# A change to a kernel

A Trainium2 kernel in Tile. Each change is traced through the code before it is run; then its result is given, and at the end why.

## The inputs

From the reference program:

~~~python
D_MODEL = 1024
BATCH = 1
SEQ = 128
DEPTH = 1
DEC_BATCH = 1
DEC_SEQ = 1024
PAST_LEN = 128
GRID_W = 64
H_A = 4
DK_A = 128
DV_A = 128
D_A = H_A * DV_A
CONV_K = 5
CHUNK_A = 64
H_B = 4
DK_B = 64
DV_B = 128
D_B = H_B * DV_B
CHUNK_B = 128
ROPE_BASE = 10000.0
D_MIX = D_A + D_B
D_IN = 3 * D_A + D_A + 2 * H_A + 2 * H_A + 2 * H_B * DK_B + D_B + D_B
D_FF = 4 * D_MODEL
ALPHA = (2.0 * DEPTH) ** 0.25
BETA_DN = (8.0 * DEPTH) ** -0.25
kernel_name = "hybrid_deltanet_retention_dit_step"
_first_inputs = setup_inputs
_narrow_inputs = setup_inputs
~~~

The reference program's inputs, by name, type and shape:

~~~text
x_prompt: float32 [1, 128, 1024]
x_sample: float32 [1, 1024, 1024]
c: float32 [1, 1024]
state_delta: float32 [1, 1, 2, 4, 128, 128]
state_ret: float32 [1, 1, 2, 4, 64, 128]
c_ctx: float32 [1024]
w_mod: float32 [1, 1024, 6144]
b_mod: float32 [1, 6144]
w_in: float32 [1, 1024, 3600]
conv_w: float32 [1, 5, 1536]
a_log: float32 [1, 2, 4]
dt_bias: float32 [1, 2, 4]
norm_a_w: float32 [1, 128]
gn_w: float32 [1, 512]
gn_b: float32 [1, 512]
w_o: float32 [1, 1024, 1024]
ln1_w: float32 [1, 1024]
ln1_b: float32 [1, 1024]
w_ff1: float32 [1, 1024, 4096]
b_ff1: float32 [1, 4096]
w_ff2: float32 [1, 4096, 1024]
b_ff2: float32 [1, 1024]
ln2_w: float32 [1, 1024]
ln2_b: float32 [1, 1024]
~~~

## The kernel

This version passes the check below. Parts that the changes do not touch are left out, as marked.

~~~python
from contextlib import ExitStack
import numpy as np
import concourse.bass as bass
import concourse.tile as tile
from concourse import mybir
from concourse._compat import with_exitstack
F32 = mybir.dt.float32
F32R = mybir.dt.float32r
AF = mybir.ActivationFunctionType
ALU = mybir.AluOpType
PSUM = bass.MemoryType.PSUM
DRAM = bass.MemoryType.DRAM
AX = mybir.AxisListType
D = 1024
NT = 1152
NCH = 9
DFF = 4096
ALPHA = 2.0 ** 0.25
FIN = "F0 S0 F1 F2 N0 H0^2500 F3 S2^150 S1^400 S3^150 N1 N2 F4^400 F5 H2^50 N3^150 F6 S4^6000 E3 F7 B6 F8 N4^1000 S5^6000 N5^6000 E1 E5^2500 B7 N6^150 N7^400 E6^150 E4^400 B8^50 E7^50 H8^150"
EB = 512
STA = "x0^150 x4^1000 m2 x1^1000 x5^150 x3^50 x2^400 x6^1000 m0^50 l1 x7^50 l0^50 l2^50 x8 l3^150 l4 m3 l5 m1^1000 g01 g00 l7^1000 l6^400 l8 g02 g03 g10 g21 g12^2500 g22^2500 g11^150 g20^1000 g14^400 g13^150 g23 g06^400 g27 g17 g05^2500 g24^6000 g26^50 g15^2500 g25^150 g04 g07^50 g16^150"
RET = "V2 K0 Q0^150 Z0 V0 S0 O0 V1^400 S1^2500 D^150 N0^150 T0 O1^1000 M1 Q1 N1^2500 T1 K1 Z1^50 M2^1000 M3^50 S2 M0^50 O2^2500 V3^150 N2 S3 T2 O3^1000 N3^1000 T3^50"
DEL = "P0 i0 v0^1000 P1^50 m0^2500 G1 i1 G5 v1^150 b0 s0 P2 G6 b1^50 n0 t0^6000 m1 i2^150 v2 s1 P3 i3 n1 b2^1000 t1^2500 m2 G7 v3 s2^50 G0^150 G4 b3^2500 G2 m3 W^1000 n2 t2^150 s3^400 G3^50 n3^400 O^150 R0 t3^50 R1^1000 R2 R3 R4 R5"
OPS = "L0 M0 L1^1000 L2^400 L3^1000 M1 A0^400 A1 M2 B0^150 A2 L4^400 B1 M3 C0 M4 A3 L5 L6^50 B2 C1 M5 L7 L8 A4 M6 B3 C3 M7 C2 A5 B4 A6^400 B5 A7 M8 C4 C5 B6"
FFS = "F11 F01 A8 B7 B8^2500 F12 F02 C7 F21 C6^150 C8^6000 F22"
NEG = -1.0e30
C_ID, C_TF, C_TB, C_ONE, C_MASK, C_DR, C_XI, C_ZETA, C_GAM, C_SEL, C_AB, C_END = (
    0, 128, 256, 384, 512, 768, 1280, 1792, 1800, 1804, 1806, 1822,
)
def shape_constants():
    i = np.arange(128)
    pack = np.zeros((128, C_END), np.float64)
    pack[:, C_ID:C_ID + 128] = np.eye(128)
    pack[:, C_TF:C_TF + 128] = i[:, None] <= i[None, :]
    pack[:, C_TB:C_TB + 128] = i[:, None] >= i[None, :]
    pack[:, C_ONE:C_ONE + 128] = 1.0
    pack[:, C_MASK:C_MASK + 128] = np.where(i[:, None] <= i[None, :], 0.0, NEG)
    pack[:, C_MASK + 128:C_MASK + 256] = np.where(i[:, None] >= i[None, :], 0.0, NEG)
    lg = np.log1p(-np.exp2(np.float32(-5.0) - np.arange(4, dtype=np.float32))).astype(np.float32).astype(np.float64)
    for h in range(4):
        lf, lb = lg[h], lg[3 - h]
        d = i[None, :] - i[:, None]
        m = np.where(d >= 0, np.exp(lf * np.maximum(d, 0)), 0.0)
        m = m + np.where(d <= 0, np.exp(lb * np.maximum(-d, 0)), 0.0)
        pack[:, C_DR + h * 128:C_DR + (h + 1) * 128] = 0.125 * m
        pack[:64, C_XI + h * 128:C_XI + (h + 1) * 128] = 0.125 * np.exp(lf * (i[None, :] + 1.0))
        pack[64:, C_XI + h * 128:C_XI + (h + 1) * 128] = 0.125 * np.exp(lb * (128.0 - i[None, :]))
        pack[:, C_ZETA + 2 * h] = np.exp(lf * (127.0 - i))
        pack[:, C_ZETA + 2 * h + 1] = np.exp(lb * i)
        pack[:64, C_GAM + h] = np.exp(lf * 128.0)
        pack[64:, C_GAM + h] = np.exp(lb * 128.0)
    for g in range(4):
        for c in range(2):
            pack[32 * g + c, C_SEL + c] = 1.0
        for c in range(16):
            pack[32 * g + c, C_AB + c] = 1.0
    t = np.arange(1024)
    inv = (10000.0 ** (-np.arange(16, dtype=np.float32) / np.float32(16))).astype(np.float32)
    ang = np.concatenate(
        [(t // 64).astype(np.float32)[:, None] * inv, (t % 64).astype(np.float32)[:, None] * inv], -1
    ).astype(np.float32).astype(np.float64)
    cos, sin = np.cos(ang).T, np.sin(ang).T
    rope = np.zeros((128, 2, 1024))
    for b in range(4):
        rope[32 * b:32 * b + 32, 0] = cos
        rope[32 * b:32 * b + 32, 1] = sin if b % 2 else -sin
    return pack.astype(np.float32), rope.reshape(128, 2048).astype(np.float32)
@with_exitstack
def layer_kernel(ctx: ExitStack, tc: tile.TileContext, A, O):
    nc = tc.nc
    V, S, G, T = nc.vector, nc.scalar, nc.gpsimd, nc.tensor
    def dma(out, in_):
        nc.sync.dma_start(out=out, in_=in_)
    xp, xs = A["x_prompt"][0], A["x_sample"][0]
    yp, ys = O[0][0], O[1][0]
    w_mod, w_in, w_o = A["w_mod"][0], A["w_in"][0], A["w_o"][0]
    w_ff1, w_ff2 = A["w_ff1"][0], A["w_ff2"][0]
    sdelta, sret = A["state_delta"][0, 0], A["state_ret"][0, 0]
    nsd, nsr = O[2][0, 0], O[3][0, 0]
    cpack, crope = A["c_pack"], A["c_rope"]
    def xrow(t):
        return xp if t == 0 else xs[(t - 1) * 128:t * 128]
    def yrow(t):
        return yp if t == 0 else ys[(t - 1) * 128:t * 128]
    cpool = ctx.enter_context(tc.tile_pool(name="cpool", bufs=1))
    dram = ctx.enter_context(tc.tile_pool(name="dram", bufs=1, space=DRAM))
    hpool = ctx.enter_context(tc.tile_pool(name="hpool", bufs=1))
    wpool = ctx.enter_context(tc.tile_pool(name="wpool", bufs=1))
    psum = ctx.enter_context(tc.tile_pool(name="psum", bufs=1, space=PSUM))
    banks = dict(mm=2, s=3, c0=1, c1=1, co=1)
    turns = dict(mm=["mm"], s=["s"])
    def pt(tag):
        return psum.tile([128, 512], F32, tag=tag, name=tag, bufs=banks[tag])
    def pmm():
        turns["mm"].append(turns["mm"].pop(0))
        return pt(turns["mm"][-1])
    def pss():
        turns["s"].append(turns["s"].pop(0))
        return pt(turns["s"][-1])
    GD = dram.tile([4, 1024], F32, name="GD")
    GR = dram.tile([72, 128], F32, name="GR")
    OT = dram.tile([1024, NT], F32, name="OT")
    GT = dram.tile([1024, NT], F32, name="GT")
    X1 = dram.tile([NT, 1024], F32, name="X1")
    ident = cpool.tile([128, 128], F32, name="ident")
    dma(ident, cpack[:, C_ID:C_ID + 128])
    sel = cpool.tile([128, 2], F32, name="sel")
    dma(sel, cpack[:, C_SEL:C_SEL + 2])
    vec1 = cpool.tile([128, 73], F32, name="vec1")
    vec2 = cpool.tile([128, 92], F32, name="vec2")
    modT = cpool.tile([128, 48, 2], F32, name="modT")
    ex = cpool.tile([128, 2, 9], F32, name="ex")
    one = cpool.tile([128, 1], F32, name="one")
    G.memset(one, 1.0)
    G.memset(ex[:, 0, :], -0.5)
    G.memset(ex[:, 1, :], 0.5)
    beta, ngc, egc, ekd, egl = (
        cpool.tile([128, 9, 8], F32, name=n) for n in ("beta", "ngc", "egc", "ekd", "egl")
    )
    def pool(name, side="left"):
        p = tc.tile_pool(name=name, bufs=1, side=side, reuse_waits="tile")
        e = ExitStack()
        p = e.enter_context(p)
        return p, e.close
    def sb(pool, shape, tag, bufs=1, dt=F32):
        return pool.tile(shape, dt, tag=tag, name=tag, bufs=bufs)
    def rsqrt(pool, out, in_, n):
        G.tensor_tensor(out=out, in0=in_, in1=ex[:, 0, 0:n], op=ALU.pow)
    def split(pool_hi, pool_lo, src):
        S.copy(out=pool_hi, in_=src)
        V.tensor_tensor(out=pool_lo, in0=src, in1=pool_hi.bitcast(F32), op=ALU.subtract)
    def load_split(hi, lo, raw, src):
        dma(raw, src)
        split(hi, lo, raw)
    def w_tiles():
        return (
            sb(wpool, [128, 4, 128], "wh", 4, F32R), sb(wpool, [128, 4, 128], "wl", 4, F32R),
            sb(wpool, [128, 4, 128], "wr", 2),
        )
    def load_w(src):
        w = []
        for k in (0, 4):
            hi, lo, raw = w_tiles()
            load_split(hi, lo, raw, src[128 * k:128 * k + 512].rearrange("(k p) c -> p k c", p=128))
            w.append((hi, lo))
        return w
    hH, hL = [None] * 3, [None] * 3
    def new_h():
        for c in range(3):
            hH[c] = sb(hpool, [128, 8, 384], f"hH{c}", 1, F32R)
            hL[c] = sb(hpool, [128, 8, 384], f"hL{c}", 1, F32R)
    def dense(w, c):
        p = pmm()
        for k in range(8):
            hi, lo = w[k // 4]
            for a, (x, y) in enumerate(((hi, hH), (hi, hL), (lo, hH))):
                T.matmul(
                    p[:, 0:384], x[:, k % 4, :], y[c][:, k, :],
                    start=(k == 0 and a == 0), stop=(k == 7 and a == 2),
                )
        return p
    def mod_raw_mm(pool, tag, bufs, e0, n, pp, w):
        p = pp()
        for c0 in range(0, n, w):
            for i in range(2):
                raw = sb(pool, [128, 4, w], tag, bufs)
                src = w_mod[512 * i:512 * i + 512, e0 + c0:e0 + c0 + w]
                dma(raw, src.rearrange("(k p) c -> p k c", p=128))
                for q in range(4):
                    T.matmul(
                        p[32 * q:32 * q + 32, c0:c0 + w], cs[:, 4 * i + q, :], raw[:, q, :], start=(i == 0), stop=(i == 1),
                        tile_position=(0, 32 * q),
                    )
        return p
    def mod_block(pool, tag, bufs, e0, n, spool, stag, sbufs, pp=pss, pq=pss, w=512):
        p = mod_raw_mm(pool, tag, bufs, e0, n, pp, w)
        part = sb(spool, [128, n], stag, sbufs)
        S.copy(out=part, in_=p[:, 0:n])
        q = pq()
        if e0 // 1024 in (2, 5):
            T.matmul(q[0:2, 0:n], sel, part, start=True, stop=True)
            brow = sb(spool, [128, n], stag, sbufs)[0:2]
            dma(brow, A["b_mod"][0:1, e0:e0 + n].to_broadcast([2, n]))
            V.tensor_tensor(out=brow, in0=q[0:2, 0:n], in1=brow, op=ALU.add)
            v = 0 if e0 // 1024 == 2 else 2
            dma(GD[v:v + 2, e0 % 1024:e0 % 1024 + n], brow)
        else:
            m = n // 128
            for j in range(m):
                T.matmul(q[:, 2 * j:2 * j + 2], part[:, 128 * j:128 * j + 128], sel, start=True, stop=True)
            e = e0 // 128
            V.tensor_tensor(
                out=modT[:, e:e + m, :], in0=q[:, 0:2 * m].rearrange("p (a b) -> p a b", b=2),
                in1=vec1[:, 16 + e:16 + e + m, None].to_broadcast([128, m, 2]), op=ALU.add,
            )
            if e0 // 1024 in (1, 4):
                V.tensor_scalar(out=modT[:, e:e + m, :], in0=modT[:, e:e + m, :], scalar1=1.0, scalar2=None, op0=ALU.add)
    def stats(pool, x, n, eps):
        h = n // 512
        st = sb(pool, [128, 2, 6], "lnst", 2)
        for j in range(h):
            V.bn_stats(out=st[:, j, :], in_=x[:, 512 * j:512 * j + 512])
        mv = sb(pool, [128, 4], "lnmv", 4)
        V.bn_aggr(out=mv[:, 0:2], in_=st[:, 0:h, :])
        V.tensor_scalar(out=mv[:, 2:3], in0=mv[:, 0:1], scalar1=-1.0, scalar2=None, op0=ALU.mult)
        V.tensor_scalar(out=mv[:, 1:2], in0=mv[:, 1:2], scalar1=eps, scalar2=None, op0=ALU.add)
        rsqrt(pool, mv[:, 3:4], mv[:, 1:2], 1)
        return mv
    def act_normalise(pool, out, x, mv):
        G.tensor_tensor(out=mv[:, 2:3], in0=mv[:, 2:3], in1=mv[:, 3:4], op=ALU.mult)
        S.activation(out=out, in_=x, func=AF.Identity, scale=mv[:, 3:4], bias=mv[:, 2:3])
    fin = {}
    def act_stats(pool, x, n, eps):
        if "trash" not in fin:
            fin["trash"] = flat(sb(hpool, [128, 8, 384], "hH0", 1))[:, 0:n]
        mv = sb(pool, [128, 4], "lnmv", 4)
        S.activation(out=x, in_=x, func=AF.Identity, accum_out=mv[:, 0:1])
        S.mul(out=mv[:, 2:3], in_=mv[:, 0:1], mul=-1.0 / n)
        S.activation(out=fin["trash"], in_=x, func=AF.Square, bias=mv[:, 2:3], accum_out=mv[:, 1:2])
        V.tensor_scalar(out=mv[:, 1:2], in0=mv[:, 1:2], scalar1=1.0 / n, scalar2=eps, op0=ALU.mult, op1=ALU.add)
        rsqrt(pool, mv[:, 3:4], mv[:, 1:2], 1)
        return mv
    def run(order, stages):
        for step in order.split():
            name, _, ahead = step.partition("^")
            if ahead:
                tc.cur_priority -= int(ahead)
            stages[name[0]](int(name[1:] or 0))
            if ahead:
                tc.cur_priority += int(ahead)
    new_h()
    de, close_de = pool("da", "right")
    cs = sb(de, [128, 8, 32], "cs")
    G.memset(cs, 0.0)
    with tc.tile_pool(name="start", bufs=1) as st:
        xts = {}
        def x_load(t):
            xts[t] = sb(st, [128, 1024], "x", 9)
            dma(xts[t], xrow(t))
        r1 = sb(st, [73, 128], "r1")
        dma(r1[0:8], A["c_ctx"].rearrange("(a b) -> a b", b=128))
        dma(r1[8:16], A["c"][0].rearrange("(a b) -> a b", b=128))
        dma(r1[16:64], A["b_mod"][0].rearrange("(a b) -> a b", b=128))
        dma(r1[64:68], A["gn_w"][0].rearrange("(a b) -> a b", b=128))
        dma(r1[68:72], A["gn_b"][0].rearrange("(a b) -> a b", b=128))
        dma(r1[72:73], A["norm_a_w"])
        r2 = sb(st, [92, 128], "r2")
        dma(r2[0:60], A["conv_w"][0].rearrange("t (a b) -> (t a) b", b=128))
        dma(r2[60:92], A["b_ff1"][0].rearrange("(a b) -> a b", b=128))
        p = pss()
        T.transpose(p[:, 0:73], r1, ident[0:73, 0:73])
        V.tensor_copy(out=vec1, in_=p[:, 0:73])
        p = pss()
        T.transpose(p[:, 0:92], r2, ident[0:92, 0:92])
        V.tensor_copy(out=vec2, in_=p[:, 0:92])
        S.activation(out=cs[:, :, 0], in_=vec1[:, 0:8], func=AF.Silu)
        S.activation(out=cs[:, :, 1], in_=vec1[:, 8:16], func=AF.Silu)
        turns["s"] = ["s", "s", "s", "mm", "mm"]
        def mod_early(e):
            mod_block(
                st, "wm", 4, EB * e, EB, st, "part", 2, lambda: pt(("co", "c1")[EB * e // 1024]), lambda: pt("c0")
            )
        def ln_x(t):
            act_normalise(st, xts[t], xts[t], stats(st, xts[t], 1024, 1e-6))
        def modulate_x(i):
            c, k = divmod(i, 10)
            p = pss()
            for j in range(3):
                T.transpose(p[:, 128 * j:128 * j + 128], xts[3 * c + j][:, 128 * k:128 * k + 128], ident)
            tmp = sb(st, [128, 384], "tmp", 3)
            for lo_, hi_, m in [(0, 128, 0), (128, 384, 1)] if c == 0 else [(0, 384, 1)]:
                S.activation(
                    out=hH[c][:, k, lo_:hi_], in_=p[:, lo_:hi_], func=AF.Identity,
                    scale=modT[:, 8 + k, m:m + 1], bias=modT[:, k, m:m + 1],
                )
                if c < 2:
                    V.tensor_scalar(
                        out=tmp[:, lo_:hi_], in0=p[:, lo_:hi_], scalar1=modT[:, 8 + k, m:m + 1],
                        scalar2=modT[:, k, m:m + 1], op0=ALU.mult, op1=ALU.add,
                    )
                else:
                    S.activation(
                        out=tmp[:, lo_:hi_], in_=p[:, lo_:hi_], func=AF.Identity,
                        scale=modT[:, 8 + k, m:m + 1], bias=modT[:, k, m:m + 1],
                    )
            (G if k % 2 else V).tensor_tensor(
                out=hL[c][:, k, :], in0=tmp, in1=hH[c][:, k, :].bitcast(F32), op=ALU.subtract
            )
        run(STA, dict(m=mod_early, l=ln_x, g=modulate_x, x=x_load))
    turns["s"] = ["s"]
    def flat(t, n=NT):
        return t.rearrange("p a b -> p (a b)")
    def decay():
        with tc.tile_pool(name="ab", bufs=1, side="right", reuse_waits="tile") as rp:
            selab = sb(rp, [128, 16], "selab")
            dma(selab, cpack[:, C_AB:C_AB + 16])
            wr = sb(rp, [128, 8, 32], "abr")
            G.memset(wr, 0.0)
            dma(wr[:, :, 0:16], w_in[:, 2048:2064].rearrange("(k p) c -> p k c", p=128))
            ab = sb(rp, [128, 9, 16], "ab")
            q = pt("c1")
            for c in range(3):
                p = pmm()
                for i in range(2):
                    for a, y in enumerate((hH, hL)):
                        for g_ in range(4):
                            T.matmul(
                                p[32 * g_:32 * g_ + 32, 0:384], wr[:, 4 * i + g_, :], y[c][:, 4 * i + g_, :].bitcast(F32),
                                start=(i == a == 0), stop=(i == a == 1), tile_position=(0, 32 * g_),
                            )
                part = sb(rp, [128, 384], "part", 2)
                S.copy(out=part, in_=p[:, 0:384])
                for j in range(3):
                    n = 3 * c + j
                    T.matmul(q[:, 16 * n:16 * n + 16], part[:, 128 * j:128 * j + 128], selab, start=True, stop=True)
            V.tensor_copy(out=ab, in_=q[:, 0:144].rearrange("p (a b) -> p a b", b=16))
            dtb = sb(rp, [128, 8], "dtb")
            dma(dtb, A["dt_bias"].rearrange("z d h -> z (d h)").to_broadcast([128, 8]))
            na = sb(rp, [128, 8], "na")
            dma(na, A["a_log"].rearrange("z d h -> z (d h)").to_broadcast([128, 8]))
            S.activation(out=na, in_=na, func=AF.Exp)
            t1 = sb(rp, [128, 9, 8], "t1")
            t2 = sb(rp, [128, 9, 8], "t2")
            g = sb(rp, [128, 9, 8], "g")
            gcs = sb(rp, [128, 9, 8], "gcs")
            V.tensor_tensor(out=t1, in0=ab[:, :, 0:8], in1=dtb[:, None, :].to_broadcast([128, 9, 8]), op=ALU.add)
            S.activation(out=t2, in_=t1, func=AF.Abs)
            S.activation(out=t2, in_=t2, func=AF.Exp, scale=-1.0)
            S.activation(out=beta, in_=ab[:, :, 8:16], func=AF.Exp, scale=-1.0)
            S.activation(out=t2, in_=t2, func=AF.Ln, bias=1.0)
            V.scalar_tensor_tensor(out=g, in0=t1, scalar=0.0, in1=t2, op0=ALU.max, op1=ALU.add)
            V.scalar_tensor_tensor(
                out=g, in0=g, scalar=-1.0, in1=na[:, None, :].to_broadcast([128, 9, 8]), op0=ALU.mult, op1=ALU.mult
            )
            V.tensor_scalar(out=beta, in0=beta, scalar1=1.0, scalar2=None, op0=ALU.add)
            V.reciprocal(out=beta, in_=beta)
            tri = sb(rp, [128, 3, 128], "tri")
            dma(tri.rearrange("p a b -> p (a b)"), cpack[:, C_TF:C_TF + 384])
            p = pss()
            for d in range(2):
                T.matmul(p[:, 36 * d:36 * d + 36], tri[:, d, :], g[:, :, 4 * d:4 * d + 4], start=True, stop=True)
            T.matmul(p[:, 72:144], tri[:, 2, :], flat(g), start=True, stop=True)
            for d in range(2):
                V.tensor_copy(
                    out=gcs[:, :, 4 * d:4 * d + 4], in_=p[:, 36 * d:36 * d + 36].rearrange("p (a b) -> p a b", b=4)
                )
            S.activation(out=egc, in_=gcs, func=AF.Exp)
            V.tensor_scalar(out=ngc, in0=gcs, scalar1=-1.0, scalar2=None, op0=ALU.mult)
            S.activation(out=egl, in_=p[:, 72:144].rearrange("p (a b) -> p a b", b=8), func=AF.Exp)
            V.tensor_tensor(out=ekd, in0=p[:, 72:144].rearrange("p (a b) -> p a b", b=8), in1=gcs, op=ALU.subtract)
            S.activation(out=ekd, in_=ekd, func=AF.Exp)
            p = pss()
            T.transpose(p[0:72, 0:128], flat(gcs), ident)
            gct = sb(rp, [72, 128], "gct")
            S.copy(out=gct, in_=p[0:72, 0:128])
            dma(GR, gct)
    with tc.tile_pool(name="ret", bufs=1) as rp:
        cosin = sb(rp, [128, 2, 1024], "cosin")
        dma(cosin.rearrange("p a b -> p (a b)"), crope)
        dret = sb(rp, [128, 4, 128], "dret")
        dma(dret.rearrange("p a b -> p (a b)"), cpack[:, C_DR:C_DR + 512])
        xi = sb(rp, [128, 4, 128], "xi")
        dma(xi.rearrange("p a b -> p (a b)"), cpack[:, C_XI:C_XI + 512])
        zg = sb(rp, [128, 12], "zg")
        dma(zg, cpack[:, C_ZETA:C_ZETA + 12])
        def proj(col, dst):
            w = load_w(w_in[:, col:col + 128])
            for c in range(3):
                p = dense(w, c)
                S.copy(out=flat(dst)[:, 384 * c:384 * c + 384], in_=p[:, 0:384])
        def rope(t):
            sw = sb(rp, [128, 1024], "sw", 1)
            for b in range(4):
                dma(sw[32 * b:32 * b + 32], flat(t)[32 * (b ^ 1):32 * (b ^ 1) + 32, 128:])
            G.tensor_tensor(out=sw, in0=sw, in1=cosin[:, 1, :], op=ALU.mult)
            V.tensor_tensor(out=flat(t)[:, 128:], in0=flat(t)[:, 128:], in1=cosin[:, 0, :], op=ALU.mult)
            V.tensor_tensor(out=flat(t)[:, 128:], in0=flat(t)[:, 128:], in1=sw, op=ALU.add)
        rs = {}
        def r_keys(pr):
            kT = sb(rp, [128, 9, 128], "kT")
            proj(2320 + 128 * pr, kT)
            rope(kT)
            rs["k", pr] = kT
        def r_queries(pr):
            qT = sb(rp, [128, 9, 128], "qT")
            proj(2064 + 128 * pr, qT)
            rope(qT)
            rs["q", pr] = qT
        def r_decayed(pr):
            kT = rs["k", pr]
            kz = sb(rp, [128, 9, 4, 64], "kz")
            for n0 in (0, 4, 8):
                m = min(4, 9 - n0)
                p = pss()
                for j in range(m):
                    T.transpose(p[:, 128 * j:128 * j + 128], kT[:, n0 + j, :], ident)
                for j in range(m):
                    V.tensor_tensor(
# ... lines 399 to 406 left out
        def r_mod(h):
            for eb in (4 + 2 * h, 5 + 2 * h):
                mod_block(rp, "wm", 2, 512 * eb, 512, rp, "part", 2, lambda: pt("co"), lambda: pt("c0"), 256)
        def r_values(h):
            vT = sb(rp, [128, 9, 128], "vT", 1)
            proj(2576 + 128 * h, vT)
            vt = sb(rp, [128, 9, 128], "vt", 2)
            for n0 in (0, 4, 8):
                m = min(4, 9 - n0)
                p = pss()
                for j in range(m):
                    T.transpose(p[:, 128 * j:128 * j + 128], vT[:, n0 + j, :], ident)
                S.copy(out=flat(vt)[:, 128 * n0:128 * (n0 + m)], in_=p[:, 0:128 * m])
            rs["v", h] = vt
        def r_states(h):
# ... lines 422 to 431 left out
            for n0 in (0, 1, 5):
                m = 1 if n0 == 0 else 4
                p = pss()
                for j in range(m):
                    T.matmul(
# ... lines 437 to 463 left out
        def r_out(h):
# ... lines 465 to 469 left out
            for n0 in (0, 4, 8):
                m = min(4, 9 - n0)
                p = pss()
                for j in range(m):
                    T.matmul(
# ... lines 475 to 481 left out
                )
                p = pss()
                for j in range(m):
                    n = n0 + j
# ... lines 486 to 511 left out
        def r_store(h):
            o = rs["o", h]
            for n0 in (0, 4, 8):
                m = min(4, 9 - n0)
                p = pss()
                for j in range(m):
                    T.transpose(p[:, 128 * j:128 * j + 128], o[:, n0 + j, :], ident)
                oe = sb(rp, [128, 512], "oe", 2)
                S.activation(
                    out=oe[:, 0:128 * m], in_=p[:, 0:128 * m], func=AF.Identity,
                    scale=vec1[:, 64 + h:65 + h], bias=vec1[:, 68 + h:69 + h],
                )
                dma(OT[512 + 128 * h:640 + 128 * h, 128 * n0:128 * (n0 + m)], oe[:, 0:128 * m])
        run(RET, dict(
            K=r_keys, Q=r_queries, Z=r_decayed, M=r_mod, V=r_values, S=r_states, O=r_out, N=r_norm, T=r_store,
            D=lambda i: decay(),
# ... lines 528 to 531 left out
    maskfb = sb(db, [128, 2, 128], "maskfb")
    dma(maskfb.rearrange("p a b -> p (a b)"), cpack[:, C_MASK:C_MASK + 256])
    st = {}
    def off(n):
        return 128 * n + (4 if n else 0)
    def project(h):
        qk = sb(dp if h % 2 else de, [128, 2, 1156], f"qk{h % 2}", 1)
        vy = sb(de, [128, 1156], "vy", 1)
        for i, ct in enumerate((4 + h, h, 8 + h)):
# ... lines 541 to 551 left out
            y = qk[:, i, :] if i < 2 else vy
            S.activation(out=y, in_=raw[:, 2:1158], func=AF.Copy, scale=vec2[:, 24 + ct:25 + ct])
            for tap in (0, 1, 3, 4):
                V.scalar_tensor_tensor(
                    out=y, in0=raw[:, tap:tap + 1156], scalar=vec2[:, 12 * tap + ct:12 * tap + ct + 1],
                    in1=y, op0=ALU.mult, op1=ALU.add,
                )
            S.activation(out=y, in_=y, func=AF.Silu)
            if i < 2:
                if i == 0:
                    ss = sb(dp, [128, 2, 9], "ss", 2)
                for n0 in (0, 4, 8):
                    m = min(4, 9 - n0)
                    p = pss()
                    for j in range(m):
                        o_ = off(n0 + j)
                        T.transpose(p[:, 128 * j:128 * j + 128], y[:, o_:o_ + 128], ident)
                    for j in range(m):
                        pj = p[:, 128 * j:128 * j + 128]
                        S.activation(out=pj, in_=pj, func=AF.Square, accum_out=ss[:, i, n0 + j:n0 + j + 1])
            if i == 0:
                sc = sb(dp, [128, 3, 9], "sc", 2)
# ... lines 574 to 584 left out
                )
        st[h] = dict(qk=qk, vy=vy, ss=ss, sc=sc, cc=cc)
    def intra(h):
        q_ = st[h]
        qk, cc = q_["qk"], q_["cc"]
        UP = sb(dp if h % 2 else db, [128, 18, 2, 128], f"UP{h % 2}", 1)
        for g3 in range(3):
# ... lines 592 to 600 left out
            for j in range(3):
                n = 3 * g3 + j
                for d in range(2):
                    S.activation(
                        out=gr[:, j, d, :], in_=gr[:, j, d, :], func=AF.Exp,
                        bias=ngc[:, n, 4 * d + h:4 * d + h + 1],
                    )
                p = pss()
                T.matmul(
                    p[:, 0:256], qk[:, 0, off(n):off(n) + 128], qk[:, :, off(n):off(n) + 128], start=True, stop=True
# ... lines 611 to 618 left out
    def invert(h):
        UP = st[h]["UP"]
        D1 = dram.tile([2, 4, 9, 32, 32], F32, tag="D1", name="D1", bufs=2)
        D2 = dram.tile([2, 36, 1024], F32, tag="D2", name="D2", bufs=2)
        N = sb(db, [128, 32, 32], "invA", 1)[0:100]
        R = sb(db, [128, 32, 32], "invB", 1)[0:100]
# ... lines 625 to 634 left out
        V.tensor_copy(out=N[64:100], in_=R[64:100].rearrange("p j i -> p i j"))
        V.tensor_scalar(out=R, in0=N, scalar1=-1.0, scalar2=None, op0=ALU.mult)
# ... lines 637 to 645 left out
        V.tensor_copy(out=N[64:100], in_=R[64:100].rearrange("p j i -> p i j"))
# ... lines 647 to 654 left out
    def merge(h):
        UP = st[h]["UP"]
        XT = flat(sb(db, [128, 32, 32], "invA", 1))[:, 0:864].rearrange("p (n i) -> p n i", i=96)
        G.memset(XT[0:32, :, 32:64], 0.0)
        G.memset(XT[96:128, :, 0:32], 0.0)
        VV = flat(sb(db, [128, 32, 32], "invB", 1))
        V32 = VV[:, 0:288].rearrange("p (n i) -> p n i", i=32)
        V64 = VV[:, 288:864].rearrange("p (n i) -> p n i", i=64)
        def blk(d, a, n, b, s=32):
            return UP[a:a + s, 9 * d + n, 0, b:b + s]
        def three(ap, i):
            return ap.rearrange("p (n i) -> p n i", i=i)
        for b in range(4):
            for d in range(2):
                if b != (3 if d == 0 else 0):
                    x0 = 32 * (b % 2) if b // 2 == d else 64
                    V.transpose(
                        out=XT[32 * b:32 * b + 32, :, x0:x0 + 32],
                        in_=UP[32 * b:32 * b + 32, 9 * d:9 * d + 9, 0, 32 * b:32 * b + 32],
                    )
        pa, pb = [None, None], [None, None]
        for d in range(2):
            one, two = (0, 32) if d == 0 else (32, 0)
            xc = 32 * d
            pa[d] = pt(f"c{d}")
            for n in range(9):
                for base in (0, 64):
                    a, b = base + one, base + two
                    x0 = xc if base == 64 * d else 64
                    T.matmul(
                        pa[d][b:b + 32, 32 * n:32 * n + 32], blk(d, a, n, b),
                        XT[a:a + 32, n, x0:x0 + 32], start=True, stop=True, tile_position=(a, b),
                    )
            for i, base in enumerate((0, 64)):
# ... lines 689 to 694 left out
        for d in range(2):
            one, two = (0, 32) if d == 0 else (32, 0)
            keep = 64 * d
            xc = 32 * d
            pb[d] = pt(f"c{d}")
            for n in range(9):
                for base in (0, 64):
# ... lines 702 to 719 left out
        for n0, m in ((0, 5), (5, 4)):
            for d in range(2):
                a, b = 64 * d, 64 - 64 * d
                pa[d] = pt(f"c{d}")
                for j in range(m):
                    T.matmul(
# ... lines 726 to 732 left out
            for d in range(2):
                a, b = 64 * d, 64 - 64 * d
                pb[d] = pt(f"c{d}")
                for j in range(m):
                    T.matmul(
# ... lines 738 to 743 left out
    def by_token(h):
        q_ = st[h]
        qk, vy, sc = q_["qk"], q_.pop("vy"), q_["sc"]
        vn = sb(dp, [128, 9, 128], "vn", 1)
        kt = sb(dp, [128, 9, 128], "kt", 1)
        for n0 in (0, 4, 8):
            m = min(4, 9 - n0)
            p = pss()
            for j in range(m):
                o_ = off(n0 + j)
                T.transpose(p[:, 128 * j:128 * j + 128], vy[:, o_:o_ + 128], ident)
            V.scalar_tensor_tensor(
                out=vn[:, n0:n0 + m], in0=p[:, 0:128 * m].rearrange("p (a b) -> p a b", b=128), scalar=-1.0,
                in1=sc[:, 2, n0:n0 + m, None].to_broadcast([128, m, 128]), op0=ALU.mult, op1=ALU.mult,
            )
            p = pss()
            for j in range(m):
                o_ = off(n0 + j)
                T.transpose(p[:, 128 * j:128 * j + 128], qk[:, 0, o_:o_ + 128], ident)
            S.copy(out=flat(kt)[:, 128 * n0:128 * (n0 + m)], in_=p[:, 0:128 * m])
        q_.update(vn=vn, kt=kt)
    def scan(h):
        q_ = st[h]
        qk, UP, vn, kt, cc = q_["qk"], q_["UP"], q_["vn"], q_["kt"], q_["cc"]
        o = sb(dp, [128, 9, 128], "o", 1)
# ... lines 769 to 774 left out
        for step in (8, 0, 1, 2, 3, 4, 5, 6, 7) if h == 3 else range(9):
            for d in range(2):
# ... lines 777 to 782 left out
                else:
                    p = pt(f"c{d}")
                    T.matmul(p[:, 0:128], qk[:, 0, off(n):off(n) + 128], old, start=True, stop=True)
                    r = sb(dp, [128, 128], f"r{d}", 1)
# ... lines 787 to 789 left out
                    )
                p = pt(f"c{d}")
                T.matmul(p[:, 0:128], UP[:, m_, 0, :], r, start=True, stop=True)
                last = (d == 0 and n == 8) or (d == 1 and n == 1)
                if not last:
                    y2 = sb(dp, [128, 128], f"yd{d}", 1)
                    S.activation(out=y2, in_=p[:, 0:128], func=AF.Copy, scale=cc[:, 1, n, d:d + 1])
                y = sb(dp, [128, 128], f"yv{d}", 2)
                S.copy(out=y, in_=p[:, 0:128])
                if not last:
                    p = pt(f"c{d}")
                    T.matmul(p[:, 0:128], kt[:, n, :], y2, start=True, stop=True)
                    if n == 0:
# ... lines 803 to 805 left out
                    else:
# ... lines 807 to 811 left out
                        Sd[d] = s_
                p = pt("co")
                if n > 0:
                    T.matmul(p[:, 128:256], qk[:, 1, off(n):off(n) + 128], old, start=True, stop=True)
# ... lines 816 to 822 left out
                elif first:
                    S.activation(out=o[:, n, :], in_=p[:, 128:256], func=AF.Copy, scale=egc[:, n, e:e + 1])
                    V.tensor_tensor(out=o[:, n, :], in0=o[:, n, :], in1=p[:, 0:128], op=ALU.subtract)
                else:
# ... lines 827 to 831 left out
                if not first:
                    S.activation(out=y, in_=o[:, n, :], func=AF.Square, accum_out=ms[:, 0, n:n + 1])
        q_.update(o=o, ms=ms)
    def norm(h):
        o, ms, ss = st[h]["o"], st[h]["ms"], st[h]["ss"]
        V.tensor_scalar(out=ms[:, 1], in0=ss[:, 1], scalar1=1e-6, scalar2=1.28e-4, op0=ALU.add, op1=ALU.mult)
        for a, b in ((2, 8), (0, 2), (8, 9)) if h == 3 else ((0, 9),):
            V.scalar_tensor_tensor(
                out=ms[:, 2, a:b], in0=ms[:, 0, a:b], scalar=1.0 / 128, in1=ms[:, 1, a:b], op0=ALU.mult, op1=ALU.add
            )
            rsqrt(dp, ms[:, 3, a:b], ms[:, 2, a:b], b - a)
            (V if h == 3 else G).tensor_tensor(
                out=o[:, a:b], in0=o[:, a:b], in1=ms[:, 3, a:b, None].to_broadcast([128, b - a, 128]), op=ALU.mult
            )
    def to_channels(h):
        o = st[h]["o"]
        for n0 in (4, 0, 8):
            m = min(4, 9 - n0)
            if h == 3:
                g_ = sb(dp, [128, 512], "oe", 2)[:, 0:128 * m]
                dma(g_, GT[384:512, 128 * n0:128 * (n0 + m)])
            p = pss()
            for j in range(m):
                T.transpose(p[:, 128 * j:128 * j + 128], o[:, n0 + j, :], ident)
            if h == 3:
                V.scalar_tensor_tensor(
                    out=g_, in0=p[:, 0:128 * m], scalar=vec1[:, 72:73], in1=g_, op0=ALU.mult, op1=ALU.mult
                )
                split(o3[:, 0, 128 * n0:128 * (n0 + m)], o3[:, 1, 128 * n0:128 * (n0 + m)], g_)
            else:
                oe = sb(dp, [128, 512], "oe", 2)
                S.activation(out=oe[:, 0:128 * m], in_=p[:, 0:128 * m], func=AF.Identity, scale=vec1[:, 72:73])
                dma(OT[128 * h:128 * h + 128, 128 * n0:128 * (n0 + m)], oe[:, 0:128 * m])
        del st[h]
    def gate(h):
        col = 1536 + 128 * h if h < 4 else 3088 + 128 * (h - 4)
        w = load_w(w_in[:, col:col + 128])
        for c in range(3):
            p = dense(w, c)
            gt = sb(dp, [128, 384], "gt", 2)
            S.activation(out=gt, in_=p[:, 0:384], func=AF.Silu)
            dma(GT[128 * h:128 * h + 128, 384 * c:384 * c + 384], gt)
    def load_wo(k):
        for j in (0, 512):
            raw = sb(ow if k != 3 else op, [128, 512], "wor", 1)
            load_split(wo[k][0][:, j:j + 512], wo[k][1][:, j:j + 512], raw, w_o[128 * k:128 * k + 128, j:j + 512])
    wo = {}
    ORDER = (4, 5, 3, 6, 7, 8, 2, 1, 0)
    parts, spare = [], []
    def heads_in(k, t):
        oh, ol, o = w_tiles()
        g_ = sb(wpool, [128, 4, 128], "wr", 2)
        m = 4 if k else 3
        for x, src in ((g_, GT), (o, OT)):
            dma(x[:, 0:m], src[128 * k:128 * (k + m), 128 * t:128 * t + 128].rearrange("(k p) t -> p k t", p=128))
        G.tensor_tensor(out=g_[:, 0:m], in0=o[:, 0:m], in1=g_[:, 0:m], op=ALU.mult)
        split(oh[:, 0:m], ol[:, 0:m], g_[:, 0:m])
        return [oh[:, j, :] for j in range(m)], [ol[:, j, :] for j in range(m)]
    def out_mm(p, x, k0, js, first, last):
        for k in range(4):
            for a, (y, z) in enumerate(((0, 0), (1, 0), (0, 1))):
                T.matmul(
                    p, x[y][k], wo[k0 + k][z][:, js], start=(first and a == k == 0), stop=(last and a == 2 and k == 3)
                )
    def half_out(i):
# ... lines 897 to 907 left out
        for j in range(2):
            p = (pss, pmm)[j]()
            js = slice(512 * j, 512 * j + 512)
            out_mm(p, x, 4, js, True, True)
            V.tensor_tensor(out=dst[:, js], in0=p, in1=spare[5][:, js], op=ALU.mult)
        V.scalar_tensor_tensor(out=dst, in0=xt, scalar=ALPHA, in1=dst, op0=ALU.mult, op1=ALU.add)
    def close_early(_):
        nonlocal close_ow, ow
        close_db()
        close_de()
        ow, close_ow = pool("ow", "right")
        for k in (4, 5, 6, 7, 0, 1, 2):
            wo[k] = [sb(ow, [128, 1024], f"wo{z}{k}", 1, F32R) for z in "hl"]
            load_wo(k)
    def open_o3(_):
        nonlocal o3
        o3 = flat(sb(hpool, [128, 8, 384], "hH0", 1, F32R))[:, 0:2304].rearrange("p (a b) -> p a b", a=2)
    run(DEL, dict(
        P=project, i=intra, v=invert, b=by_token, m=merge, s=scan, n=norm, t=to_channels, G=gate, R=half_out,
        W=close_early, O=open_o3,
    ))
    close_dp()
    turns.update(mm=["mm", "mm", "c0"], s=["s", "s", "s", "c1", "co"])
    new_h()
    op, close_op = pool("op")
# ... lines 933 to 940 left out
    def op_load(i):
        t = ORDER[i]
        x = heads_in(0, t)
        for y in range(2):
            x[y].append(o3[:, y, 128 * t:128 * t + 128])
        oht[i] = (heads_in(4, t), x) if i > 5 else (x,)
        m = min(t, 1)
        if m not in g1:
            g1[m] = sb(op, [128, 1024], "g1", 1)
            dma(g1[m], GD[m:m + 1, :].to_broadcast([128, 1024]))
    def op_mm(i):
# ... lines 952 to 957 left out
        for j in range(2):
            js = slice(512 * j, 512 * j + 512)
            p = pss()
            if i > 5:
                out_mm(p, x[0], 4, js, True, False)
# ... lines 963 to 970 left out
    def norm1(i):
        t = ORDER[i]
        r = rt[i]
        act_normalise(op, r, r, stats(op, r, 1024, 1e-6))
        V.tensor_tensor(out=r, in0=r, in1=l1w, op=ALU.mult)
        G.tensor_tensor(out=r, in0=r, in1=l1b, op=ALU.add)
        dma(X1[128 * t:128 * t + 128], r)
    def norm2(i):
        n2[i] = sb(op, [128, 1024], "n2", 2)
        r = rt.pop(i)
        act_normalise(op, n2[i], r, stats(op, r, 1024, 1e-6))
    def modulate(i):
# ... lines 983 to 986 left out
        for k0 in (0, 4):
            p = pss()
            for k in range(4):
                T.transpose(p[:, 128 * k:128 * k + 128], x[:, 128 * (k0 + k):128 * (k0 + k) + 128], ident)
            tmp = sb(op, [128, 4, 128], "tmp", 2)
            for k in range(4):
                kk = k0 + k
                S.activation(
                    out=tmp[:, k, :], in_=p[:, 128 * k:128 * k + 128], func=AF.Identity,
                    scale=modT[:, 32 + kk, m:m + 1], bias=modT[:, 24 + kk, m:m + 1],
                )
            split(hH[c][:, k0:k0 + 4, 128 * j:128 * j + 128], hL[c][:, k0:k0 + 4, 128 * j:128 * j + 128], tmp)
    n2 = {}
    run(OPS, dict(L=op_load, M=op_mm, A=norm1, B=norm2, C=modulate))
    close_ow()
    NF = 32
# ... lines 1003 to 1020 left out
    def ff1_chunk(x, f, c):
        w, (hs, ls) = x[0], x[1][c]
        p = dense(w, c)
        a = sb(fr, [128, 384], "rl", 3)
        S.activation(out=a, in_=p[:, 0:384], func=AF.Relu, bias=vec2[:, 60 + f:61 + f])
        G.tensor_tensor(out=a, in0=a, in1=a, op=ALU.mult)
        S.copy(out=hs, in_=a)
        V.tensor_tensor(out=ls, in0=a, in1=hs.bitcast(F32), op=ALU.subtract)
    early = {}
    def ff1_early(i):
        f, c = divmod(i, 10)
        if f not in early:
            early[f] = ff1_begin(f)
        ff1_chunk(early[f], f, c)
    run(FFS, dict(A=norm1, B=norm2, C=modulate, F=ff1_early))
    close_op()
    with tc.tile_pool(name="fp", bufs=1) as fp:
        acc = [sb(fp, [128, 1024], f"acc{t}") for t in range(9)]
        def ff1(f):
            x = early[f] if f < 3 else ff1_begin(f)
            for c in range(1) if f < 3 else (1, 0, 2) if f == NF - 1 else range(3):
                ff1_chunk(x, f, c)
            return x[1]
        def load_w2(f):
            raw = sb(fp, [128, 1024], "w2r", 1)
            dma(raw, w_ff2[128 * f:128 * f + 128, :])
            if f < NF - 1:
                hi, lo = (sb(fr, [128, 1024], n, 3, F32R) for n in ("w2h", "w2l"))
            else:
                hi, lo = (flat(sb(hpool, [128, 8, 384], n, 1, F32R))[:, 0:1024] for n in ("hH1", "hL1"))
            split(hi, lo, raw)
            return hi, lo
        def row(tag, bufs, src):
            t = sb(fp, [128, 1024], tag, bufs)
            dma(t, src.to_broadcast([128, 1024]))
            return t
        def ff2(b, fs, t, final):
            for j in range(2):
                p = pss()
                js = slice(512 * j, 512 * j + 512)
                ts = slice(128 * (t % 3), 128 * (t % 3) + 128)
# ... lines 1062 to 1074 left out
        def last_ff2(b, fs, t):
            if t < 2:
                fin["g2"] = row("g2", 1, GD[2 + t:3 + t, :])
            ff2(b, fs, t, True)
        def before_last(t):
            m = min(t, 1)
            if t < 2:
                fin["g2"] = row("g2", 1, GD[2 + m:3 + m, :])
            x1 = sb(fp, [128, 1024], "b2", 1)
            dma(x1, X1[128 * t:128 * t + 128])
            G.tensor_tensor(out=acc[t], in0=acc[t], in1=fin["g2"], op=ALU.mult)
            V.scalar_tensor_tensor(out=acc[t], in0=x1, scalar=ALPHA, in1=acc[t], op0=ALU.mult, op1=ALU.add)
        def finish(t, engines):
            u = acc[t]
# ... lines 1089 to 1108 left out
        def ff1_to(f):
            while nxt[0] <= min(f, NF - 1):
                acts[nxt[0]] = ff1(nxt[0])
                nxt[0] += 1
        ff1_to(3 - 1)
        for b, fs in enumerate(blocks):
# ... lines 1115 to 1119 left out
            if final:
# ... lines 1121 to 1123 left out
                run(FIN, dict(
                    F=lambda t: last_ff2(b, fs, t),
                    S=lambda t: mvs.update({t: act_stats(fp, acc[t], 1024, 1e-6)}),
                    B=lambda t: mvs.update({t: stats(fp, acc[t], 1024, 1e-6)}),
                    N=lambda t: act_normalise(fp, acc[t], acc[t], mvs[t]),
                    E=lambda t: finish(t, (V, G)),
                    H=lambda t: finish(t, (G, G)),
                    X=lambda t: finish(t, (V, V)),
# ... lines 1132 to 1139 left out
_INS = [
    "x_prompt", "x_sample", "c", "state_delta", "state_ret", "c_ctx", "w_mod", "b_mod", "w_in", "conv_w", "a_log",
    "dt_bias", "norm_a_w", "gn_w", "gn_b", "w_o", "ln1_w", "ln1_b", "w_ff1", "b_ff1", "w_ff2", "b_ff2", "ln2_w", "ln2_b",
]
_OUTS = [(1, 128, 1024), (1, 1024, 1024), (1, 1, 2, 4, 128, 128), (1, 1, 2, 4, 64, 128)]
def kernel(**inputs):
# ... lines 1146 to 1151 left out
    for name, a in host.items():
        arrays[f"in_{name}_dram"] = a
        args[name] = nc.dram_tensor(f"in_{name}_dram", a.shape, mybir.dt.from_np(a.dtype), kind="ExternalInput").ap()
    outs = [
        nc.dram_tensor(f"out_{i}_dram", shape, F32, kind="ExternalOutput").ap() for i, shape in enumerate(_OUTS)
# ... lines 1157 to 1162 left out
~~~

## The check

Each version is built for the chip and then run in the instruction-level simulator with its race detector on. The run must end, and the outputs must be finite and agree with the reference within bounds. A version can fail by a data race, a semaphore race, a deadlock, NaN or inf, wrong values, a read of memory that it has not written, or a refusal by the build. The simulator fills memory that was never written with NaN and refuses most reads of bytes that still belong to an earlier tile. Tile gives a tile its slot at its first write; tiles of one tag take their slots in the order in which the code first writes them, while other ready work may be reordered; a deadlock over slots is found when the kernel is built. The race detector takes semaphore waits and drains, with what follows from them, as order. Queue order serves between TensorE's matmuls and transposes, except in the row-tile case below; on another engine it does not order a compute instruction's write after an earlier compute instruction's read, whatever the distance. It also counts as data races, when nothing orders them, two engines on one PSUM bank and 32-partition quadrant, reads included; two matmuls from different row tiles of one tiling mode into one bank and quadrant; and two Pool instructions in which different Q7 cores both read or both write the same 16 partitions, the cores being counted from each operand's start partition. A wait on an engine's compute instruction covers its earlier compute instructions. Most reads of SBUF or PSUM bytes last written under another tensor's name are refused, padding included.

## Change 1, to the kernel above

~~~diff
--- before.py
+++ after.py
@@ -17,8 +17,11 @@
 DFF = 4096
 ALPHA = 2.0 ** 0.25
 FIN = "F0 S0 F1 F2 N0 H0^2500 F3 S2^150 S1^400 S3^150 N1 N2 F4^400 F5 H2^50 N3^150 F6 S4^6000 E3 F7 B6 F8 N4^1000 S5^6000 N5^6000 E1 E5^2500 B7 N6^150 N7^400 E6^150 E4^400 B8^50 E7^50 H8^150"
-EB = 512
-STA = "x0^150 x4^1000 m2 x1^1000 x5^150 x3^50 x2^400 x6^1000 m0^50 l1 x7^50 l0^50 l2^50 x8 l3^150 l4 m3 l5 m1^1000 g01 g00 l7^1000 l6^400 l8 g02 g03 g10 g21 g12^2500 g22^2500 g11^150 g20^1000 g14^400 g13^150 g23 g06^400 g27 g17 g05^2500 g24^6000 g26^50 g15^2500 g25^150 g04 g07^50 g16^150"
+EARLY = ((1024, 512), (0, 512), (1536, 256), (512, 256), (1792, 256), (768, 256))
+STA = (
+    "x0 x1 x2 m0 l0 l1 l2 v0 x3 x4 m1 l3 l4 x5 x6 g00 g01 g02 g03 l5 l6 m2 x7 x8 g10 g11 g12 g13 l7 l8 m3 "
+    "g20 g21 g22 g23 v1 g04 g05 g14 g15 g24 g25 m4 m5 g06 g07 g16 g17 g26 g27"
+)
 RET = "V2 K0 Q0^150 Z0 V0 S0 O0 V1^400 S1^2500 D^150 N0^150 T0 O1^1000 M1 Q1 N1^2500 T1 K1 Z1^50 M2^1000 M3^50 S2 M0^50 O2^2500 V3^150 N2 S3 T2 O3^1000 N3^1000 T3^50"
 DEL = "P0 i0 v0^1000 P1^50 m0^2500 G1 i1 G5 v1^150 b0 s0 P2 G6 b1^50 n0 t0^6000 m1 i2^150 v2 s1 P3 i3 n1 b2^1000 t1^2500 m2 G7 v3 s2^50 G0^150 G4 b3^2500 G2 m3 W^1000 n2 t2^150 s3^400 G3^50 n3^400 O^150 R0 t3^50 R1^1000 R2 R3 R4 R5"
 OPS = "L0 M0 L1^1000 L2^400 L3^1000 M1 A0^400 A1 M2 B0^150 A2 L4^400 B1 M3 C0 M4 A3 L5 L6^50 B2 C1 M5 L7 L8 A4 M6 B3 C3 M7 C2 A5 B4 A6^400 B5 A7 M8 C4 C5 B6"
@@ -103,9 +106,7 @@
     GT = dram.tile([1024, NT], F32, name="GT")
     X1 = dram.tile([NT, 1024], F32, name="X1")
     ident = cpool.tile([128, 128], F32, name="ident")
-    dma(ident, cpack[:, C_ID:C_ID + 128])
     sel = cpool.tile([128, 2], F32, name="sel")
-    dma(sel, cpack[:, C_SEL:C_SEL + 2])
     vec1 = cpool.tile([128, 73], F32, name="vec1")
     vec2 = cpool.tile([128, 92], F32, name="vec2")
     modT = cpool.tile([128, 48, 2], F32, name="modT")
@@ -237,28 +238,37 @@
         def x_load(t):
             xts[t] = sb(st, [128, 1024], "x", 9)
             dma(xts[t], xrow(t))
-        r1 = sb(st, [73, 128], "r1")
-        dma(r1[0:8], A["c_ctx"].rearrange("(a b) -> a b", b=128))
-        dma(r1[8:16], A["c"][0].rearrange("(a b) -> a b", b=128))
-        dma(r1[16:64], A["b_mod"][0].rearrange("(a b) -> a b", b=128))
-        dma(r1[64:68], A["gn_w"][0].rearrange("(a b) -> a b", b=128))
-        dma(r1[68:72], A["gn_b"][0].rearrange("(a b) -> a b", b=128))
-        dma(r1[72:73], A["norm_a_w"])
-        r2 = sb(st, [92, 128], "r2")
-        dma(r2[0:60], A["conv_w"][0].rearrange("t (a b) -> (t a) b", b=128))
-        dma(r2[60:92], A["b_ff1"][0].rearrange("(a b) -> a b", b=128))
+        rc = sb(st, [16, 128], "rc")
+        dma(rc[0:8], A["c_ctx"].rearrange("(a b) -> a b", b=128))
+        dma(rc[8:16], A["c"][0].rearrange("(a b) -> a b", b=128))
+        dma(ident, cpack[:, C_ID:C_ID + 128])
+        dma(sel, cpack[:, C_SEL:C_SEL + 2])
         p = pss()
-        T.transpose(p[:, 0:73], r1, ident[0:73, 0:73])
-        V.tensor_copy(out=vec1, in_=p[:, 0:73])
-        p = pss()
-        T.transpose(p[:, 0:92], r2, ident[0:92, 0:92])
-        V.tensor_copy(out=vec2, in_=p[:, 0:92])
-        S.activation(out=cs[:, :, 0], in_=vec1[:, 0:8], func=AF.Silu)
-        S.activation(out=cs[:, :, 1], in_=vec1[:, 8:16], func=AF.Silu)
+        T.transpose(p[:, 0:16], rc, ident[0:16, 0:16])
+        S.activation(out=cs[:, :, 0], in_=p[:, 0:8], func=AF.Silu)
+        S.activation(out=cs[:, :, 1], in_=p[:, 8:16], func=AF.Silu)
+        def vectors(i):
+            if i == 0:
+                r1 = sb(st, [73, 128], "r1")
+                dma(r1[0:48], A["b_mod"][0].rearrange("(a b) -> a b", b=128))
+                dma(r1[48:52], A["gn_w"][0].rearrange("(a b) -> a b", b=128))
+                dma(r1[52:56], A["gn_b"][0].rearrange("(a b) -> a b", b=128))
+                dma(r1[56:57], A["norm_a_w"])
+                p = pss()
+                T.transpose(p[:, 0:57], r1[0:57], ident[0:57, 0:57])
+                V.tensor_copy(out=vec1[:, 16:73], in_=p[:, 0:57])
+            else:
+                r2 = sb(st, [92, 128], "r2")
+                dma(r2[0:60], A["conv_w"][0].rearrange("t (a b) -> (t a) b", b=128))
+                dma(r2[60:92], A["b_ff1"][0].rearrange("(a b) -> a b", b=128))
+                p = pss()
+                T.transpose(p[:, 0:92], r2, ident[0:92, 0:92])
+                V.tensor_copy(out=vec2, in_=p[:, 0:92])
         turns["s"] = ["s", "s", "s", "mm", "mm"]
-        def mod_early(e):
+        def mod_early(i):
+            e0, n = EARLY[i]
             mod_block(
-                st, "wm", 4, EB * e, EB, st, "part", 2, lambda: pt(("co", "c1")[EB * e // 1024]), lambda: pt("c0")
+                st, "wm", 4, e0, n, st, "part", 2, lambda: pt(("co", "c1")[e0 // 1024]), lambda: pt("c0"), n
             )
         def ln_x(t):
             act_normalise(st, xts[t], xts[t], stats(st, xts[t], 1024, 1e-6))
@@ -286,7 +296,7 @@
             (G if k % 2 else V).tensor_tensor(
                 out=hL[c][:, k, :], in0=tmp, in1=hH[c][:, k, :].bitcast(F32), op=ALU.subtract
             )
-        run(STA, dict(m=mod_early, l=ln_x, g=modulate_x, x=x_load))
+        run(STA, dict(v=vectors, m=mod_early, l=ln_x, g=modulate_x, x=x_load))
     turns["s"] = ["s"]
     def flat(t, n=NT):
         return t.rearrange("p a b -> p (a b)")
~~~

### Trace

1. The diff, hunk by hunk.
 - Header: `EB` goes. `EARLY` lists six (e0, n) blocks. `STA` is a new order with no `^` priority offsets and a new stage letter `v`.
 - Setup: the two DMAs into `ident` and `sel` leave this place.
 - Start pool: `r1`/`r2` and their transposes are replaced by `rc` [16, 128], whose transpose feeds two Silu activations straight from PSUM. `vectors(i)` now writes `vec1[:, 16:73]` (i = 0) or `vec2` (i = 1). Tags touched: "rc", "r1", "r2", and `pss` tag "s", or "mm" after the `turns` change.
 - `mod_early(i)` takes e0, n from `EARLY` and passes w = n. PSUM tags co/c1 and c0; pool tags "wm" and "part".
 - `run` gains `v=vectors`.

2. Moved DMAs. `dma(ident, ...)` and `dma(sel, ...)` now come after the `rc` loads. Does anything read them earlier? Between the old place and the new one stand allocations, function definitions, `G.memset` of `one`, `ex` and `cs`, and `new_h()`. The first reader of `ident` is `T.transpose(p[:, 0:16], rc, ident[0:16, 0:16])`, two lines below its DMA. The first reader of `sel` is in `mod_block`, from the first `m` step. The new position closes it.

3. `rc`. Rows 0:8 take `c_ctx` (1024 values as 8 x 128) and rows 8:16 take `c[0]`, so all 16 rows are written before the transpose. The output `p[:, 0:16]` is 128 partitions by 16 columns of one bank. The activations read `p[:, 0:8]` and `p[:, 8:16]` and write `cs[:, :, 0]` and `cs[:, :, 1]`, each [128, 8]. ScalarE may read PSUM by the Trainium skill's PSUM page. The `cs` memset on Pool is traced before them, and Tile orders the overlapping writes. The values equal the old ones, which came from `vec1[:, 0:16]`.
 Is `vec1[:, 0:16]` still read? The printed readers are `vec1[:, 16 + e:16 + e + m, None]`, `vec1[:, 64 + h...]`, `vec1[:, 68 + h...]` and `vec1[:, 72:73]`. None lies below 16.

4. `vectors(0)` layout. `r1` rows 0:48 hold b_mod, 48:52 gn_w, 52:56 gn_b and 56:57 norm_a_w. The transpose reads `r1[0:57]`, all written. Its copy goes to `vec1[:, 16:73]`, 57 columns, so b_mod is at 16..63, gn_w at 64..67, gn_b at 68..71 and norm at 72. These match the readers' offsets. Rows 57..72 of `r1` are unwritten and unread. `vectors(1)` fills 60 + 32 = 92 rows of `r2` and all of `vec2`, as before.

5. `mod_early` shapes. For m0, e0 = 1024, n = 512, w = 512: one c0 trip, two raw tiles, p from tag c1 (1024 // 1024 = 1). For m2, e0 = 1536, n = 256: tag c1, with raw [128, 4, 256] in the "wm" slots, which are sized to the largest tile. For m5, e0 = 768: tag co. The `else` branch is taken for all six, as e0 // 1024 is 0 or 1. The modT columns are m0 8..11, m1 0..3, m2 12..13, m3 4..5, m4 14..15 and m5 6..7. All sixteen are covered once, with the +1 for e0 >= 1024.

6. Coverage of the stages in `STA`. `x0`..`x8` and `l0`..`l8` each appear once. The g steps are 00-03, 10-13, 20-23, then 04, 05, 14, 15, 24, 25, then 06, 07, 16, 17, 26, 27: 24 steps. g00 needs modT 0 and 8 (m1 and m0 precede it). g04 needs modT 4 and 12 (m3 and m2 precede it). g27 needs modT 7 and 15 (m5 and m4 precede it). g10 needs l3..l5 and g20 needs l6..l8, all earlier. Every modulate read comes after its modT write.

7. The order of `v0` against the `m` steps. `run` calls each stage function as it meets it, so the code order is the string order: `x0 x1 x2 m0 l0 l1 l2 v0 ...`. m0 therefore comes before v0. What does m0 read? With e0 = 1024, e = 1024 // 128 = 8 and m = 512 // 128 = 4. The operation in `mod_block` that reads `vec1` is
 `V.tensor_tensor(out=modT[:, e:e + m, :], ..., in1=vec1[:, 16 + e:16 + e + m, None].to_broadcast([128, m, 2]), op=ALU.add)`.
 That reads `vec1[:, 24:28]`.

8. Who writes `vec1[:, 24:28]` before that read? In the old code `V.tensor_copy(out=vec1, in_=p[:, 0:73])` stood before `run(STA, ...)`. The diff removes it. The only printed writer now is `V.tensor_copy(out=vec1[:, 16:73], in_=p[:, 0:57])` inside `vectors(0)`, reached only by `v0`. `vec1` comes from `cpool.tile([128, 73], F32, name="vec1")` with no memset after it, and the start code between holds no other write to it.

9. Could the scheduler put v0's copy ahead of m0's add? Tile derives dependencies from the order in which instructions are traced. The read in m0 comes first and the write in v0 second, so the pair is a write after a read: the copy must wait for the add. Reordering of ready work cannot turn it into a read after write. Moreover `vec1` has had no write when the read is traced, so it has no slot filled by any earlier write. Whether this is reported on the read or by the values, the bytes are unwritten on every schedule.

10. Consequence in values. The four columns would be NaN fill, and modT 8..11 would become NaN, then +1. g00..g03 use these as the activation scale, so the fault would also run on into hH. That is the same root, met later than the read itself. m1 reads `vec1[:, 16:20]` after v0 in the string, so it and m2..m5 are sound. Only m0 is affected.

11. Remaining places. PSUM tag c1 (one buffer) is used by m0, m2 and m4. Each use is released after `S.copy(out=part, ...)`, and tag c0 after the modT add, in code order, so no slot cycle appears. The tile-positioned matmuls in `mod_raw_mm` use column tiles (0, 32q), which write different quadrants. `v1` comes mid-string with its own tag "r2", before later parts read `vec2`. The left-out lines (`ff1_begin`, `scan` and the others) lie after this point and do not bear on it.

12. Weighing. Everything else traced closes. One fault stands and is certain on every schedule: m0 adds `vec1[:, 24:28]` before any instruction writes `vec1`. It is met in the first modulation block, ahead of any NaN in an output. The forecast is a failure by a read of never-written memory. NaN showing up downstream, or a refusal at the build, are less likely labels for the same fault.

Verdict before the run: it reads memory that it has not written, or goes out of bounds (chance of passing: 3 in 100).

### Result

The version read memory that it had not written, or went out of bounds.

~~~text
RuntimeError: Attempt to read data for sbuf tensor vec1_76 (id: 8) accessed memory that's uninitialized
~~~

## Trying a fix

Steps 7 to 9 found this fault. The message's `vec1_76` is `vec1`, whose columns 24:28 `m0` adds before `v0` fills 16:73. The repair here traces `v0` before `m0`; reordering `STA` supplies that for every modulation block while keeping the split loads.

~~~diff
--- before.py
+++ after.py
@@ -20,5 +20,5 @@
 EARLY = ((1024, 512), (0, 512), (1536, 256), (512, 256), (1792, 256), (768, 256))
 STA = (
-    "x0 x1 x2 m0 l0 l1 l2 v0 x3 x4 m1 l3 l4 x5 x6 g00 g01 g02 g03 l5 l6 m2 x7 x8 g10 g11 g12 g13 l7 l8 m3 "
+    "x0 x1 x2 v0 m0 l0 l1 l2 x3 x4 m1 l3 l4 x5 x6 g00 g01 g02 g03 l5 l6 m2 x7 x8 g10 g11 g12 g13 l7 l8 m3 "
     "g20 g21 g22 g23 v1 g04 g05 g14 g15 g24 g25 m4 m5 g06 g07 g16 g17 g26 g27"
 )
~~~

With `v0` traced first, the copy into `vec1[:, 16:73]` becomes the writer that each addition in `mod_early` waits for. `r1` has its own tag, all 57 transposed rows are loaded, and the tile from `pss` is released after the copy, so no slot cycle or space change appears. All sixteen early columns of `modT` are covered once. The remaining risk is a later fault, perhaps in left-out lines or in the schedule without the old priority offsets, that the early stop hid. Chance of passing: 90 in 100.

The patched version passed the check.

The pass confirms that `v0` ahead of `m0` fills the bytes before the add; the patched version was not run on a chip. This cures the fault. It gives up the change's placing of `m0` and its weight loads ahead of the four `r1` loads, while the other blocks already followed `v0`. The new `STA` order and the split loads stay. The printed lines show no other place to mend.

## Why change 1 failed

The rule, which the message shows at this add, is that the simulator refuses most reads of SBUF bytes never written. In the passing kernel `V.tensor_copy(out=vec1, in_=p[:, 0:73])` stood before `run(STA, ...)`, so every stage followed it.

A chip would be harmed (not run): by the code, the add would take leftover SBUF bytes instead of b_mod, spoiling the scales in `modT` 8 to 11.

The trace in hindsight. The forecast was right. Steps 7 and 8 decided it, and step 9 rules out rescue by the scheduler. One false detail is in step 2, "two lines below its DMA": the transpose is three lines below `dma(ident, ...)`, after `dma(sel, ...)` and `p = pss()`, which leaves its conclusion standing. The result settles step 9's doubt whether the read itself or the values would be reported: the read was. The patched version's pass also supports the closures on `rc`, the moved DMAs and the row layout of `r1`. Step 3's check that nothing reads `vec1[:, 0:16]` covers printed readers alone; the pass makes a reader in the left-out lines unlikely.

To carry over. When a load that stood ahead of a staged order string becomes a stage itself, list every stage that reads its tile, bias operands included, and check that the new step which writes the bytes each of them reads comes before it in the string.
